# A change to a kernel

A Trainium2 kernel in Tile. Each change is traced through the code before it is run; then its result is given, and at the end why.

## The inputs

From the reference program:

~~~python
D_MODEL = 1024
BATCH = 1
SEQ = 1024
DEPTH = 2
N_MIXERS = 2
CONV_WIDTH = 31
HGRN_HEADS = 8
HGRN_DK = D_MODEL // HGRN_HEADS
HGRN_DV = D_MODEL // HGRN_HEADS
FORGET_DIM = HGRN_HEADS * HGRN_DK
CHUNK = 64
D_FF = 4 * D_MODEL
N_CONV_LAYERS = (DEPTH + 1) // 2
N_HGRN_LAYERS = DEPTH // 2
EPS = 1e-6
kernel_name = "hybrid_conformer_hgrn2_adaln_encoder"
_drawn_inputs = setup_inputs
def setup_inputs(seed: int = 0) -> dict:
    key = jax.random.key(seed)
    ks = jax.random.split(key, 20)
    f32 = jnp.float32
    D = D_MODEL
    def nrm(k, shape, scale):
        return jax.random.normal(k, shape, f32) * scale
    return {
        "x": nrm(ks[0], (BATCH, SEQ, D), 1.0),
        "c": nrm(ks[1], (BATCH, D), 1.0),
        "norm1_g": 1.0 + nrm(ks[2], (DEPTH, D), 0.05),
        "norm2_g": 1.0 + nrm(ks[3], (DEPTH, D), 0.05),
        "ada_w": nrm(ks[4], (DEPTH, D, 6 * D), 0.5 * D ** -0.5),
        "ada_b": nrm(ks[5], (DEPTH, 6 * D), 0.01),
        "mlp_w1": nrm(ks[6], (DEPTH, D, D_FF), D ** -0.5),
        "mlp_w2": nrm(ks[7], (DEPTH, D_FF, D), D_FF ** -0.5),
        "conv_w_in": nrm(ks[8], (N_CONV_LAYERS, D, 2 * D), D ** -0.5),
        "conv_dw_w": nrm(ks[9], (N_CONV_LAYERS, CONV_WIDTH, D), CONV_WIDTH ** -0.5),
        "conv_dw_b": nrm(ks[10], (N_CONV_LAYERS, D), 0.01),
        "conv_ln_g": 1.0 + nrm(ks[11], (N_CONV_LAYERS, D), 0.05),
        "conv_ln_b": nrm(ks[12], (N_CONV_LAYERS, D), 0.01),
        "conv_w_out": nrm(ks[13], (N_CONV_LAYERS, D, D), D ** -0.5),
        "hgrn_w_in": nrm(ks[14], (N_HGRN_LAYERS, D, 5 * D), D ** -0.5),
        "hgrn_lb_logits": nrm(ks[15], (DEPTH, FORGET_DIM), 0.5),
        "hgrn_gn_g": 1.0 + nrm(ks[16], (N_HGRN_LAYERS, D), 0.05),
        "hgrn_w_out": nrm(ks[17], (N_HGRN_LAYERS, D, D), D ** -0.5),
        "final_g": 1.0 + nrm(ks[18], (D,), 0.05),
    }
def setup_inputs(seed=0):
    import zlib
    import numpy as np
    out = dict(_drawn_inputs(seed))
    spreads = {}
    factors = {'norm1_g': 3.638,
     'conv_dw_b': 8.0,
     'conv_ln_g': 4.896,
     'conv_ln_b': 8.0,
     'hgrn_lb_logits': 6.935,
     'hgrn_gn_g': 6.413}
    for name, (base, spread) in spreads.items():
        noise = np.random.default_rng([zlib.crc32(name.encode()), seed]).standard_normal(out[name].shape)
        drawn = base * np.exp(spread * noise) if base else spread * noise
        out[name] = __import__('jax').numpy.asarray(drawn.astype(out[name].dtype))
    for name, factor in factors.items():
        out[name] = (out[name] * factor).astype(out[name].dtype)
    return out
~~~

## The kernel

This version passes the check below. Parts that the changes do not touch are left out, as marked.

~~~python
import itertools
import concourse.bass as bass
import numpy as np
from concourse import mybir
F32 = mybir.dt.float32
F32R = mybir.dt.float32r
U8 = mybir.dt.uint8
I32 = mybir.dt.int32
AF = mybir.ActivationFunctionType
ALU = mybir.AluOpType
P = 128
D = 1024
T = 1024
NB = D // P
H = 512
NH = 8
FF = 4 * D
FC = 4
NCHUNK = FF // P // FC
# ... lines 20 to 22 left out
UW = T // 2 + PAD
EPS = 1e-6
C = 128
NC = T // C
LEVELS = [1, 2, 4, 8, 16, 32, 64]
GATES = [[], [0], [], [1], [], [2], [], [3], [4, 5, 6, 7]]
QUOTA = [5] + [17] * 7 + [5, 10, 10, 10, 10, 10, 13]
NORM = 3
VSPLIT = 72
AT = [(1, 0, 8), (2, 0, 5), (2, 0, 6)]
# ... lines 33 to 41 stand in the diff
ADA_PE = [(0, 2)]
_VECS = [("c", 8), ("norm1_g", 16), ("norm2_g", 16), ("conv_dw_b", 8), ("conv_ln_g", 8), ("conv_ln_b", 8),
         ("hgrn_lb_logits", 16), ("hgrn_gn_g", 8), ("final_g", 8)]
VOFF = {}
_o = 0
for _n, _c in _VECS:
# ... lines 48 to 50 left out
class K:
    def __init__(self, tc, ins, out):
        self.tc, self.nc, self.ins, self.out = tc, tc.nc, ins, out
        self.uid = self.ndg = 0
        self.pin = self.pins = self.stay = False
        self.turn = {"acc": 0, "aux": 0}
        self.pq = self.kept = None
    def nm(self, s):
        self.uid += 1
        return f"{s}_{self.uid}"
    def t512(self, s="t"):
        return self.tp.tile([P, H], F32, tag="t", name=self.nm(s))
    def bank(self, tag):
        self.turn[tag] = (self.turn[tag] + 1) % 4
        pool = self.pq if self.pq is not None and self.turn[tag] == 3 else self.pp
        return pool.tile([P, H], F32, tag=tag, name=self.nm(tag))
    def acc(self):
        return self.bank("acc")
    def aux(self):
        return self.bank("aux")
# ... lines 71 to 148 stand in the diff
        for k in range(n):
            hi, lo = acts[k][:, 0], acts[k][:, 1]
            wh, wl = (t[:, cols] for t in w[k])
            if among and k in among:
                among[k]()
            m = self.nc.tensor.matmul(ps, wh, hi, start=(k == 0), stop=False)
            if among and k in among:
                self.tc.keep_in_program_order(m)
            self.nc.tensor.matmul(ps, wh, lo, start=False, stop=False)
            self.nc.tensor.matmul(ps, wl, hi, start=False, stop=(k == n - 1))
    def mm3_paced(self, ps, w, acts, swap=False):
        n = len(acts)
        for k in range(n):
            hi, lo = acts[k] if swap else (acts[k][:, 0], acts[k][:, 1])
            wh, wl = w[k]
            for i, (a, b) in enumerate(((wh, hi), (wh, lo), (wl, hi))):
                m = self.nc.tensor.matmul(ps, a, b, start=(k == 0 and i == 0), stop=(k == n - 1 and i == 2))
                if self.pin or self.pins and k + i == 0:
# ... lines 167 to 169 left out
    def split(self, dst, src, eng=None):
        self.nc.scalar.copy(out=dst[:, 0], in_=src)
        return (eng or self.nc.vector).tensor_tensor(out=dst[:, 1], in0=src, in1=dst[:, 0].bitcast(F32),
                                                     op=ALU.subtract)
    def setup(self):
# ... lines 175 to 187 left out
        self.mod = cp.tile([P, 2, 6, NB], F32, name="mod")
        self.AB = cp.tile([P, 2, 2, NB], F32, name="AB")
# ... lines 190 to 193 left out
    def V(self, name, layer=0):
# ... lines 195 to 204 left out
    def load_masks(self):
        nc = self.nc
        self.masks = self.cp.tile([P, len(LEVELS), P], U8, name="masks")
        st = self.ada_tile(2)[:, 0:len(LEVELS) * P]
        nc.sync.dma_start(out=st, in_=self.ins["masks"])
        nc.scalar.copy(out=self.masks.rearrange("p l t -> p (l t)"), in_=st)
    def lower_bounds(self):
        nc, cp = self.nc, self.cp
        l0, l1 = self.V("hgrn_lb_logits", 0), self.V("hgrn_lb_logits", 1)
        w = cp.tile([P, 5, NB], F32, name="lbw")
        e = w[:, 0:2]
        nc.vector.tensor_tensor(out=w[:, 2], in0=l0, in1=l1, op=ALU.max)
        nc.vector.tensor_tensor(out=w[:, 0], in0=l0, in1=w[:, 2], op=ALU.subtract)
        nc.vector.tensor_tensor(out=w[:, 1], in0=l1, in1=w[:, 2], op=ALU.subtract)
        nc.scalar.activation(out=e, in_=e, func=AF.Exp)
        nc.vector.tensor_tensor(out=w[:, 2], in0=w[:, 0], in1=w[:, 1], op=ALU.add)
        nc.vector.reciprocal(out=w[:, 2], in_=w[:, 2])
        nc.vector.tensor_tensor(out=w[:, 0], in0=w[:, 0], in1=w[:, 2], op=ALU.mult)
        nc.vector.tensor_tensor(out=w[:, 1], in0=w[:, 1], in1=w[:, 2], op=ALU.mult)
        nc.vector.tensor_tensor(out=w[:, 1], in0=w[:, 0], in1=w[:, 1], op=ALU.add)
        nc.vector.tensor_tensor(out=w[:, 3], in0=w[:, 1], in1=w[:, 0], op=ALU.subtract)
# ... lines 226 to 231 stand in the diff
    def cond_rows(self, bufs):
        nc = self.nc
        out = self.sp.tile([P, D], F32, tag="cond", name=self.nm("cond"), bufs=1) if bufs else self.ada_tile(bufs)
        if self.kept is not None:
            nc.sync.dma_start(out=out, in_=self.kept.broadcast_to([P, D]))
            return out
        self.kept = self.dp.tile([1, D], F32, name="kept")
        for s in range(2):
            c, v = (self.t512(t)[0:1] for t in ("c", "silu"))
            nc.sync.dma_start(out=c, in_=self.ins["c"][:, self.hs(s)])
            nc.scalar.activation(out=v, in_=c, func=AF.Sigmoid)
            nc.vector.tensor_tensor(out=v, in0=c, in1=v, op=ALU.mult)
            ps = self.aux()
            nc.tensor.matmul(ps, self.ones_m[0:1], v, start=True, stop=True)
            nc.scalar.copy(out=out[:, self.hs(s)], in_=ps)
        nc.sync.dma_start(out=self.kept, in_=out[0:1])
        return out
    def ada(self, layer, part, cond, tile, eng="vector", late=False):
        nc = self.nc
        for b in range(NB):
            if layer == part == 0 and b == NB - 1:
                eng = "vector"
            raw = tile()
# ... lines 255 to 277 left out
    def ada_pe(self, layer, part, steps):
        nc = self.nc
        w = self.ins["ada_w"].rearrange("(k p) n -> p k n", p=P)
        ps = [self.acc() for _ in range(2)]
        for k in range(NB):
            raw = self.hp.tile([P, D], F32, tag="h", name=self.nm("raw"))
# ... lines 284 to 291 left out
        rows = []
# ... lines 293 to 296 left out
        ps = self.aux()
        for b in range(NB):
            nc.tensor.matmul(ps[:, b:b + 1], rows[b], self.ones_c[0:1], start=True, stop=True)
        self.ada_done(layer, part, ps[:, 0:NB], 0, NB)
        yield
    def ada_done(self, layer, part, src, b, n, eng=None):
        nc = self.nc
        o = (layer * 6 + part) * NB + b
        m = self.mod[:, layer, part, b:b + n]
        eng = eng or nc.vector
        eng.tensor_tensor(out=m, in0=src, in1=self.adab[:, o:o + n], op=ALU.add)
        if part in (1, 4):
            g = self.V("norm1_g" if part == 1 else "norm2_g", layer)[:, b:b + n]
            ab = self.AB[:, layer, part // 4, b:b + n]
            if eng is nc.vector:
                eng.scalar_tensor_tensor(out=ab, in0=m, scalar=1.0, in1=g, op0=ALU.add, op1=ALU.mult)
            else:
                eng.tensor_tensor(out=ab, in0=m, in1=g, op=ALU.mult)
                eng.tensor_tensor(out=ab, in0=ab, in1=g, op=ALU.add)
    def adas(self, items, bufs):
# ... lines 317 to 322 stand in the diff
        nc = self.nc
        ri = r.bitcast(I32)
        nc.vector.tensor_scalar(out=ri, in0=v.bitcast(I32), scalar1=1, scalar2=None, op0=ALU.logical_shift_right)
        nc.vector.tensor_scalar(out=ri, in0=ri, scalar1=-1, scalar2=0x5f3759df, op0=ALU.mult, op1=ALU.add)
        for _ in range(3):
            nc.vector.tensor_tensor(out=q, in0=r, in1=r, op=ALU.mult)
            nc.vector.scalar_tensor_tensor(out=q, in0=v, scalar=-0.5, in1=q, op0=ALU.mult, op1=ALU.mult)
            nc.vector.scalar_tensor_tensor(out=r, in0=q, scalar=1.5, in1=r, op0=ALU.add, op1=ALU.mult)
    def newton(self, ps, n=4):
        w = self.rp.tile([P, 3, 8], F32, tag="r", name=self.nm("rw"))
        v, r, q = (w[:, i, 0:n] for i in range(3))
        self.nc.vector.tensor_scalar(out=v, in0=ps[:, 0:n], scalar1=EPS, scalar2=None, op0=ALU.add)
        self.newton_rsqrt(r, v, q)
        return r
    def spread(self, r):
        nc = self.nc
        n = r.shape[-1]
# ... lines 340 to 346 left out
    def token_sums(self, ps, sq, pin=False):
# ... lines 348 to 352 left out
    def sumsq(self, srcs, npool=0, late=False):
# ... lines 354 to 356 left out
        for i in sorted(range(len(srcs)), key=lambda i: (i % n, i)):
# ... lines 358 to 362 left out
            eng, acc = (nc.vector, a) if i < n else (nc.gpsimd, pa)
# ... lines 364 to 372 left out
    def hs(self, s):
        return s if isinstance(s, slice) else slice(s * H, (s + 1) * H)
    def stages(self, srcs, npool=0, ps=None):
        st = {}
        acc = None
        n = srcs[0].shape[-1]
        for i, x in enumerate(srcs):
            sq = self.qp.tile([P, H], F32, tag="sq", name=self.nm("sq"))[:, 0:n]
            self.nc.scalar.activation(out=sq, in_=x, func=AF.Square)
            if i:
                eng = self.nc.gpsimd if i < npool else self.nc.vector
                eng.tensor_tensor(out=acc, in0=acc, in1=sq, op=ALU.add)
            else:
                acc = sq
        def sums():
            st["ps"] = self.aux() if ps is None else ps
            self.token_sums(st["ps"], acc, True)
# ... lines 390 to 401 stand in the diff
    def mod_scale(self, layer, n, s, b, r):
        t = self.t512("h")
        i = self.nc.vector.scalar_tensor_tensor(out=t, in0=self.x[b][:, self.hs(s)],
                                                scalar=self.AB[:, layer, n, b:b + 1], in1=r, op0=ALU.mult, op1=ALU.mult)
        return t, i
    def mod_split(self, layer, n, b, t):
        shift = self.gcol(layer, 3 * n, b)
        h = self.hp.tile([P, 2, H], F32R, tag="h", name=self.nm("h"))
        self.nc.scalar.activation(out=h[:, 0], in_=t, func=AF.Identity, bias=shift)
        i = self.nc.vector.scalar_tensor_tensor(out=h[:, 1], in0=t, scalar=shift, in1=h[:, 0].bitcast(F32),
                                                op0=ALU.add, op1=ALU.subtract)
        return h, i
    def mod_split_pool(self, layer, n, s, b, r):
        nc = self.nc
        h = self.hp.tile([P, 2, H], F32R, tag="h", name=self.nm("h"))
        t = self.t512("h")
        nc.vector.scalar_tensor_tensor(out=t, in0=self.x[b][:, self.hs(s)], scalar=self.AB[:, layer, n, b:b + 1],
                                       in1=r, op0=ALU.mult, op1=ALU.mult)
        nc.scalar.activation(out=t, in_=t, func=AF.Identity, bias=self.gcol(layer, 3 * n, b))
        nc.scalar.copy(out=h[:, 0], in_=t)
        nc.gpsimd.tensor_tensor(out=h[:, 1], in0=t, in1=h[:, 0].bitcast(F32), op=ALU.subtract)
        return h
    def norm_mod(self, layer, n, s, r):
        ts, res = [], []
        for b in range(NB + 2):
            if b < NB:
                t, i = self.mod_scale(layer, n, s, b, r)
                ts.append(t)
                if b:
                    self.tc.keep_in_program_order(i)
            if b >= 2:
                h, i = self.mod_split(layer, n, b - 2, ts[b - 2])
# ... lines 434 to 439 stand in the diff
            if s:
                self.tc.keep_in_program_order(i)
    def start(self):
        nc = self.nc
        cond = self.cond_rows(AW)
        for s in range(2):
            self.load_x(s)
        ps = self.aux()
        for s in range(2):
            sums, _, _ = self.stages(self.xs(s), ps=ps[:, 4 * s:])
            sums()
        r = self.newton(ps, 8)
        rs = [self.spread(r[:, 4 * s:4 * s + 4]) for s in range(2)]
# ... lines 453 to 455 left out
        def block(b):
            for s in range(2):
                if s:
                    h[s].append(self.mod_split_pool(0, 0, s, b, rs[s]))
                else:
                    t, _ = self.mod_scale(0, 0, s, b, rs[s])
# ... lines 462 to 477 left out
    def conv_in(self, b, h):
        nc, sp = self.nc, self.sp
# ... lines 480 to 498 left out
    def conv_pe(self, b, u):
        nc, sp = self.nc, self.sp
        n0, n1, late = TAPS[b]
        banks = []
        for x, w, lo, hi, more in ((u[:, 2], self.dws[:, b], 0, n0, late), (u[:, 0], self.dw[:, b, 0::2], n1, NE, 0)):
# ... lines 504 to 513 left out
    def conv_taps(self, b, u, banks, mus, ada):
        nc, sp = self.nc, self.sp
# ... lines 516 to 529 left out
        for out, x, w, n, lo, hi in ((g, u[:, 1], wo, H + 1, 0, NE - 1), (pp, u[:, 2], ws, H, n0, NE)):
# ... lines 531 to 542 left out
        bias = self.V("conv_dw_b")[:, b:b + 1]
# ... lines 544 to 558 left out
        nc.scalar.copy(out=m, in_=mu)
# ... lines 560 to 567 left out
        ps = self.aux()
# ... lines 569 to 575 left out
        for _ in ada or ():
            pass
        return r
    def conv_swish(self, ys, r, s):
        nc = self.nc
        z, ts = [], []
        pin = lambda i: self.tc.keep_in_program_order(i) if not s else None
        def scale(b):
            i = nc.vector.scalar_tensor_tensor(out=ys[b], in0=ys[b], scalar=self.V("conv_ln_g")[:, b:b + 1], in1=r,
                                               op0=ALU.mult, op1=ALU.mult)
            if b:
                pin(i)
            t = self.t512("sg")
            nc.scalar.activation(out=t, in_=ys[b], func=AF.Sigmoid, bias=self.V("conv_ln_b")[:, b:b + 1])
            ts.append(t)
# ... lines 591 to 593 left out
        def split(b):
            z.append(self.hp.tile([P, 2, H], F32R, tag="h", name=self.nm("z")))
            i = self.split(z[b], ts[b], nc.gpsimd if s else None)
            pin(i)
        for b in range(NB + 2):
            for n, f in enumerate((scale, swish, split)):
# ... lines 600 to 602 left out
    def conv_layer(self, h):
        nc, tc = self.nc, self.tc
        with tc.tile_pool(name="y", bufs=2 * NB) as self.yp:
            Y = [[], []]
            with tc.tile_pool(name="conv", bufs=3) as self.sp:
                u = None
                for u in self.conv_in(0, h):
                    pass
                mus = [self.mu.tile([P, H], F32, tag="mu", name=self.nm("mu")) for _ in range(2)]
                for b in range(NB):
# ... lines 613 to 619 stand in the diff
                    for ys, y in zip(Y, self.conv_taps(b, u, ac, mus, sc2 if b == NB - 1 else None)):
                        ys.append(y)
                    u = un
                self.conv_center(Y[0], mus[0], 0)
                next(sc2)
            with tc.tile_pool(name="convout", bufs=6) as self.sp:
# ... lines 626 to 632 stand in the diff
                tile = lambda: self.ada_tile(0)
                g4 = self.ada(0, 4, cond, tile, "gpsimd")
                z = [self.conv_swish(Y[0], r, 0)]
                r = self.conv_rms(Y[1], late=True)
                self.out_proj("co", z, 0, 0, step=lambda: next(g4, None))
                self.stay = False
                z.append(self.conv_swish(Y[1], r, 1))
                for _ in self.ada(0, 3, self.cond_rows(0), tile, "gpsimd"):
# ... lines 641 to 669 stand in the diff
            n = slice(s.start - half * H, s.stop - half * H) if isinstance(s, slice) else slice(0, H)
            acts = [ring[ch * FC + k, half][:, :, n] for k in range(FC)]
            for m in range(2):
# ... lines 673 to 688 stand in the diff
        for i, (done, part) in enumerate(zip(parts, parts[1:])):
            sums, spread, st = self.stages(self.xs(done))
            sk = SK[layer + i]
            for q in range(4):
                group(NCHUNK - 1, q, part, 3, {sk[0][1]: {sk[0][2]: sums}} if q == sk[0][0] else
                      {sk[1][1]: {sk[1][2]: spread}} if q == sk[1][0] else {})
                if q == sk[1][0]:
                    mid(done, st["r"])
    def hgrn_in(self, hd, h, out, among={}):
        nc = self.nc
        sp = self.sp
        col = slice(hd, hd + 1)
        def proj(part, s):
            ps = self.acc()
            w = self.weights(("hi", hd, part))
            for i, _ in enumerate(self.mm3_paced(ps, w, h[s])):
                f = among.get((part, s, i))
# ... lines 706 to 711 left out
        KK = [sp.tile([P, T], F32, tag="k4", name=self.nm("K"), bufs=5) for _ in range(2)]
# ... lines 713 to 739 left out
        out.update(F=F, KK=KK, QQ=QQ, q=q, ks=ks)
# ... lines 741 to 760 left out
    def scan(self, hd, e):
        nc, sp = self.nc, self.sp
        F, KK, QQ, q, ks, V = (e[n] for n in ("F", "KK", "QQ", "q", "ks", "V"))
        V = V[hd % 2]
# ... lines 765 to 773 left out
        A, B = KK
        dec = [(F[0], 0), (F[1], 0)]
        for li, c in enumerate(LEVELS):
# ... lines 777 to 791 left out
            N = sp.tile([P, T], F32, tag="k4", name=self.nm("K"), bufs=5)
# ... lines 793 to 804 left out
            A = N
# ... lines 806 to 821 left out
            else:
                src = lambda j: self.view(dec[0][0], dec[0][1] + j, [[2 * nb, 2], [2, nb]])
# ... lines 824 to 837 left out
        def states(d, grp, kt):
            S = (Sf, Sb)[d]
            at = lambda n: S[:, n % 4] if d == 0 else S[:, n]
# ... lines 841 to 852 left out
        def output(g):
            ps = self.aux()
            for j in range(4):
                n = 4 * g + j
                cs = slice(n * C, (n + 1) * C)
                o = ps[:, j * C:(j + 1) * C]
                mm = [(ST[:, cs], V[:, n])]
                if n > 0:
                    mm.append((QQ[:, 1, cs], Sf[:, n % 4]))
                if n < NC - 1:
                    mm.append((QQ[:, 0, cs], Sb[:, n]))
                for i, (a, b) in enumerate(mm):
                    nc.tensor.matmul(o, a, b, start=(i == 0), stop=(i == len(mm) - 1))
            out = self.O[hd][:, self.hs(g)]
            nc.scalar.copy(out=out, in_=ps)
            for j in range(4):
                c = slice(j * C, (j + 1) * C)
                nc.scalar.activation(out=ps[:, c], in_=out[:, c], func=AF.Square,
                                     accum_out=var[:, 4 * g + j:4 * g + j + 1])
            v = var[:, 4 * g:4 * g + 4]
            nc.vector.tensor_scalar(out=v, in0=v, scalar1=1.0 / P, scalar2=EPS, op0=ALU.mult, op1=ALU.add)
# ... lines 874 to 894 left out
        w = self.rp.tile([P, 2, NC], F32, tag="hw", name=self.nm("hw"), bufs=2)
# ... lines 896 to 907 left out
    def gate(self, hd, h):
        nc = self.nc
        w = self.weights(("hi", hd, 4))
        for s in range(2):
# ... lines 912 to 915 left out
            first = (hd, s) not in self.begun
# ... lines 917 to 931 left out
        for i, _ in enumerate(scan):
# ... lines 933 to 935 left out
    def hgrn_layer(self, h):
# ... lines 937 to 941 left out
        for hd in range(NH + 1):
            e = {}
            if hd < NH:
                self.M.append(self.xp.tile([P, T], F32, tag="x", name=self.nm("m")))
            if hd:
                self.O.append(self.M[hd] if hd < NH else
                              self.sp.tile([P, T], F32, tag="e4", name=self.nm("o"), bufs=3))
# ... lines 949 to 979 left out
    def finish(self, s, r=None, npool=NB):
        nc = self.nc
        if r is None:
            sums, spread, st = self.stages(self.xs(s))
# ... lines 984 to 987 left out
        xs = self.xs(s)
# ... lines 989 to 1000 left out
    def build(self):
        tc, nc = self.tc, self.nc
        self.plan()
        with tc.tile_pool(name="cp", bufs=1) as self.cp, tc.tile_pool(name="xp", bufs=NB) as self.xp, \
                tc.tile_pool(name="hp", bufs=2 * NB) as self.hp, tc.tile_pool(name="wp", bufs=3) as self.wp, \
                tc.tile_pool(name="tp", bufs=5) as self.tp, tc.tile_pool(name="rp", bufs=4) as self.rp, \
                tc.tile_pool(name="dp", bufs=1, space=bass.MemoryType.DRAM) as self.dp:
            self.x = [self.xp.tile([P, T], F32, tag="x", name=self.nm("x")) for _ in range(NB)]
            with tc.tile_pool(name="pp", bufs=3, space=bass.MemoryType.PSUM) as self.pp:
                self.squares(True)
                with tc.tile_pool(name="mu", bufs=2, space=bass.MemoryType.PSUM) as self.mu:
                    with tc.tile_pool(name="start", bufs=AW) as self.sp:
# ... lines 1013 to 1016 left out
                with tc.tile_pool(name="pq", bufs=1, space=bass.MemoryType.PSUM) as self.pq:
                    self.rest(z)
    def squares(self, on):
        if on:
            self.qpool = self.tc.tile_pool(name="sq", bufs=3)
            self.qp = self.qpool.__enter__()
        else:
# ... lines 1024 to 1041 stand in the diff
            assert next(gen, None) is None
        self.squares(False)
        self.part2(h2)
    def part2(self, h2):
        tc, nc = self.tc, self.nc
        spill = [self.dp.tile([P, T], F32, name=f"spill{b}") for b in range(NB)]
        for b in range(NB):
            nc.sync.dma_start(out=spill[b], in_=self.x[b])
        with tc.tile_pool(name="hgrn", bufs=2) as self.sp:
            z = self.hgrn_layer(h2)
        self.squares(True)
# ... lines 1053 to 1063 stand in the diff
def _arrays(inputs):
    a = {n: np.ascontiguousarray(inputs[n]) for n in _INS}
    cols = lambda v: np.ascontiguousarray(np.asarray(v).reshape(-1, P).T)
    a["x"] = np.ascontiguousarray(np.asarray(inputs["x"]).reshape(T, D).T)
    a["c"] = np.asarray(inputs["c"]).reshape(1, D)
    a["vecs"] = np.concatenate([cols(inputs[n]) for n, _ in _VECS], axis=1)
# ... lines 1070 to 1075 left out
    s, t = np.arange(P)[:, None], np.arange(P)[None, :]
    x = s ^ t
    a["masks"] = np.concatenate([((x >= c) & (x < 2 * c)).astype(np.float32) for c in LEVELS], axis=1)
    a["ident"] = np.eye(P, dtype=np.float32)
    return a
def kernel(**inputs):
# ... lines 1082 to 1088 stand in the diff
    out = nc.dram_tensor("out", (D, T), F32, kind="ExternalOutput").ap()
    with _tile.TileContext(nc, schedule_with_timeline_sim=True) as tc:
        K(tc, aps, out).build()
    r = _run(nc, [{f"in_{n}": a for n, a in arrays.items()}], core_ids=[0])
    return np.ascontiguousarray(r.results[0]["out"].T).reshape(1, T, D)
~~~

## The check

Each version is built for the chip and then run in the instruction-level simulator with its race detector on. The run must end, and the outputs must be finite and agree with the reference within bounds. A version can fail by a data race, a semaphore race, a deadlock, NaN or inf, wrong values, a read of memory that it has not written, or a refusal by the build. The simulator fills memory that was never written with NaN and refuses most reads of bytes that still belong to an earlier tile. Tile gives a tile its slot at its first write; tiles of one tag take their slots in the order in which the code first writes them, while other ready work may be reordered; a deadlock over slots is found when the kernel is built.

## Change 1, to the kernel above

~~~diff
--- before.py
+++ after.py
@@ -33,9 +33,13 @@
 TAPS = [(2, 16, 0)] * 6 + [(3, 16, 5), (16, 13, 0)]
 CPOOL = (5, 6, 7)
 OA = [(0, 4), (1, 2), (1, 3)]
-OB = [(0, 3), (1, 2), (1, 3)]
+OB = [(0, 1, 3), (1, 1, 2), (1, 1, 3)]
 SK = [[(0, 1, 2), (2, 0, 0)], [(1, 1, 0), (3, 1, 0)], [(1, 0, 0), (3, 0, 0)]]
+NPAIR = FF // P // 2
+KH = NB // 2
+ORDER = [1, 2, 5, 6, 3, 7, 4]
 EARLY = 2
+KEEP = 3
 QT = 256
 AW = 12
 PW = [("ci", 0, 0), ("ci", 0, 1), ("co", 3), ("co", 4)]
@@ -71,78 +75,120 @@
     def plan(self):
         i = self.ins
         L = []
-        col = lambda w, n: w[:, n * P:(n + 1) * P].rearrange("(k p) n -> p k n", p=P)
-        w_in, w_out = i["conv_w_in"][0], i["conv_w_out"][0]
+        rows = lambda w: w.rearrange("(k p) n -> p k n", p=P)
+        col = lambda w, n: rows(w[:, n * P:(n + 1) * P])
+        w_in = i["conv_w_in"][0]
+        def out(key, w):
+            for b in range(NB):
+                L.append(((key, b), [col(w, b)], "std" if b >= NB - KEEP else "spill"))
+            for b in range(NB - KEEP - 1, -1, -1):
+                L.append(((key, b, "again"), [], "again"))
         for b in range(NB):
-            L.append((("ci", b, 0), col(w_in, b)))
-            L.append((("ci", b, 1), col(w_in, NB + b)))
-        for b in range(NB):
-            L.append((("co", b), col(w_out, b)))
+            L.append((("ci", b, 0), [col(w_in, b)], "std"))
+            L.append((("ci", b, 1), [col(w_in, NB + b)], "std"))
+        out("co", i["conv_w_out"][0])
         for l in range(2):
             if l == 1:
                 hw = i["hgrn_w_in"][0]
                 for h in range(NH + 1):
                     for part in (1, 2, 0):
                         if h < NH:
-                            L.append((("hi", h, part), col(hw, part * NB + h)))
+                            L.append((("hi", h, part), [col(hw, part * NB + h)], "std"))
                     for k in range(2 if h < NH and h % 2 == 0 else 0):
                         c = 3 * D + h * P
-                        L.append((("hv", h, k), hw[k * H:(k + 1) * H, c:c + 2 * P].rearrange("(k p) n -> p k n", p=P)))
+                        L.append((("hv", h, k), [rows(hw[k * H:(k + 1) * H, c:c + 2 * P])], "std"))
                     for g in GATES[h]:
-                        L.append((("hi", g, 4), col(hw, 4 * NB + g)))
-                for b in range(NB):
-                    L.append((("ho", b), col(i["hgrn_w_out"][0], b)))
+                        L.append((("hi", g, 4), [col(hw, 4 * NB + g)], "std"))
+                out("ho", i["hgrn_w_out"][0])
             w1, w2 = i["mlp_w1"][l], i["mlp_w2"][l]
-            def second(ch):
+            for p in range(NPAIR):
+                c = slice(2 * p * P, (2 * p + 2) * P)
+                L.append((("w1", l, p), [rows(w1[k * KH * P:(k + 1) * KH * P, c]) for k in range(2)], "pair"))
+            for ch in range(NCHUNK):
                 for q in range(4):
-                    L.append((("w2", l, ch, q),
-                              w2[ch * FC * P:(ch + 1) * FC * P, q * 256:(q + 1) * 256].rearrange(
-                                  "(k p) n -> p k n", p=P)))
-            for ob in range(NCHUNK * FC):
-                L.append((("w1", l, ob), col(w1, ob)))
-                if ob % FC == 0 and ob > 0:
-                    second(ob // FC - 1)
-            second(NCHUNK - 1)
+                    L.append((("w2", l, ch, q), [rows(w2[ch * FC * P:(ch + 1) * FC * P, q * 256:(q + 1) * 256])],
+                              "std"))
         self.wlist = L
-        self.extra = {("ho", b): ("sp", "a", 1) for b in range(3, NB)}
-        self.extra.update({("w2", l, NCHUNK - 1, 3): ("sp", "a", 1) for l in range(2)})
-        self.extra.update({("co", b): ("sp", "a", 1) if b < 6 else ("yp", "y", 2) for b in range(3, NB)})
-        self.wnext = 0
-        self.raws = []
+        self.windex = {e[0]: j for j, e in enumerate(L)}
+        self.extra = {("co", b): ("sp", "a") for b in (3, 4)}
+        self.wnext = self.fnext = 0
+        self.raws = {}
         self.wready = {}
+        self.wdram = {}
+    def raw(self):
+        return self.wp.tile([P, 1024], F32, tag="raw", name=self.nm("raw"), bufs=4)
     def fetch(self, upto):
-        while self.wnext + len(self.raws) <= min(upto, len(self.wlist) - 1):
-            ap = self.wlist[self.wnext + len(self.raws)][1]
-            raw = self.wp.tile([P, 1024], F32, tag="raw", name=self.nm("raw"), bufs=2)
-            self.nc.sync.dma_start(out=raw.rearrange("p (k n) -> p k n", n=ap.shape[-1]), in_=ap)
-            self.raws.append(raw)
+        while self.fnext <= min(upto, len(self.wlist) - 1):
+            key, aps, _ = self.wlist[self.fnext]
+            self.raws[key] = []
+            for ap in aps:
+                raw = self.raw()
+                self.nc.sync.dma_start(out=raw.rearrange("p (k n) -> p k n", n=ap.shape[-1]), in_=ap)
+                self.raws[key].append(raw)
+            self.fnext += 1
     def prep(self, upto):
-        nc = self.nc
         while self.wnext <= min(upto, len(self.wlist) - 1):
             self.fetch(self.wnext)
-            key, ap = self.wlist[self.wnext]
-            raw = self.raws.pop(0)
-            n = ap.shape[-1]
-            pool, tag, m = self.extra.get(key, ("wp", None, 1))
-            pool = getattr(self, pool)
-            parts = []
-            for i in range(m):
-                c = slice(i * 1024 // m, (i + 1) * 1024 // m)
-                wh, wl = (pool.tile([P, 1024 // m], F32R, tag=tag or t, name=self.nm(t)) for t in ("wh", "wl"))
-                i = nc.scalar.copy(out=wh, in_=raw[:, c])
-                if self.stay:
-                    self.tc.keep_in_program_order(i)
-                eng = nc.gpsimd if key in PW else nc.vector
-                i = eng.tensor_tensor(out=wl, in0=raw[:, c], in1=wh.bitcast(F32), op=ALU.subtract)
-                if self.stay and eng is nc.gpsimd:
-                    self.tc.keep_in_program_order(i)
-                parts += [(wh[:, k * n:(k + 1) * n], wl[:, k * n:(k + 1) * n]) for k in range(1024 // m // n)]
-            self.wready[key] = parts
+            key, aps, kind = self.wlist[self.wnext]
+            raws = self.raws.pop(key)
+            self.wready[key] = {"std": self.prep_std, "spill": self.prep_std, "again": self.prep_again,
+                                "pair": self.prep_pair}[kind](key, aps, raws, kind)
             self.wnext += 1
+    def wtiles(self, key):
+        pool, tag = self.extra.get(key, ("wp", "w"))
+        bufs = {} if key in self.extra else {"bufs": 6}
+        return [getattr(self, pool).tile([P, 1024], F32R, tag=tag, name=self.nm(t), **bufs) for t in ("wh", "wl")]
+    def prep_std(self, key, aps, raws, kind):
+        nc = self.nc
+        raw = raws[0]
+        n = aps[0].shape[-1]
+        wh, wl = self.wtiles(key)
+        i = nc.scalar.copy(out=wh, in_=raw)
+        if self.stay:
+            self.tc.keep_in_program_order(i)
+        eng = nc.gpsimd if key in PW else nc.vector
+        i = eng.tensor_tensor(out=wl, in0=raw, in1=wh.bitcast(F32), op=ALU.subtract)
+        if self.stay and eng is nc.gpsimd:
+            self.tc.keep_in_program_order(i)
+        if kind == "spill":
+            self.wdram[key] = [self.dp.tile([P, 1024], F32, tag=t, name=t) for t in (self.nm("wd"), self.nm("wd"))]
+            for d, w in zip(self.wdram[key], (wh, wl)):
+                nc.sync.dma_start(out=d, in_=w.bitcast(F32))
+        return [(wh[:, k * n:(k + 1) * n], wl[:, k * n:(k + 1) * n]) for k in range(1024 // n)]
+    def prep_again(self, key, aps, raws, kind):
+        w = self.wtiles(key)
+        for t, d in zip(w, self.wdram[key[:2]]):
+            self.nc.sync.dma_start(out=t.bitcast(F32), in_=d)
+        return [tuple(t[:, k * P:(k + 1) * P] for t in w) for k in range(NB)]
+    def prep_pair(self, key, aps, raws, kind):
+        nc = self.nc
+        r1, r2 = (r.rearrange("p (k n) -> p k n", n=2 * P) for r in raws)
+        a11, a21, a12, a22 = (r[:, :, j * P:(j + 1) * P] for r in (r1, r2) for j in range(2))
+        s1 = self.wp.tile([P, KH, P], F32, tag="s1", name=self.nm("s1"), bufs=1)
+        ops = {}
+        def split(i, a):
+            w = self.wp.tile([P, 2, KH * P], F32R, tag="w", name=self.nm("wp"), bufs=6)
+            hi, lo = (w[:, j].rearrange("p (k n) -> p k n", n=P) for j in range(2))
+            nc.scalar.copy(out=hi, in_=a)
+            nc.vector.tensor_tensor(out=lo, in0=a, in1=hi.bitcast(F32), op=ALU.subtract)
+            ops[i] = w
+        def add(out, a, b, op=ALU.subtract):
+            nc.gpsimd.tensor_tensor(out=out, in0=a, in1=b, op=op)
+        split(1, a11)
+        split(2, a12)
+        add(s1, a21, a22, ALU.add)
+        add(a21, a11, a21)
+        split(5, s1)
+        add(a11, s1, a11)
+        split(6, a11)
+        add(a12, a12, a11)
+        split(3, a12)
+        split(7, a21)
+        split(4, a22)
+        return ops
     def weights(self, key, ahead=2):
-        i = next(j for j, (k, _) in enumerate(self.wlist) if k == key)
         if ahead:
-            self.prep(i + ahead)
+            self.prep(self.windex[key] + ahead)
         return self.wready[key]
     def mm3(self, ps, w, cols, acts, among=None):
         n = len(acts)
@@ -226,6 +272,8 @@
         nc.vector.tensor_scalar(out=w[:, 4], in0=w[:, 3], scalar1=-1.0, scalar2=1.0, op0=ALU.mult, op1=ALU.add)
         self.lb, self.lbc = w[:, 3], w[:, 4]
     def ada_tile(self, bufs):
+        if bufs == "raw":
+            return self.raw()
         if bufs:
             return self.sp.tile([P, D], F32, tag="aw", name=self.nm("aw"), bufs=bufs)
         return self.hp.tile([P, D], F32, tag="h", name=self.nm("aw"))
@@ -317,6 +365,7 @@
         cond = self.cond_rows(bufs)
         for layer, part in items:
             yield from self.ada(layer, part, cond, lambda: self.ada_tile(bufs), "gpsimd", True)
+        yield
     def gcol(self, layer, part, b):
         return self.mod[:, layer, part, b:b + 1]
     def newton_rsqrt(self, r, v, q):
@@ -390,12 +439,11 @@
         def spread():
             st["r"] = self.spread(self.newton(st["ps"], n // P))
         return sums, spread, st
-    def norm_among(self, layer, n, s, h, at):
+    def norm_among(self, layer, s, B, at):
         sums, spread, st = self.stages(self.xs(s))
-        h.append(None)
         out = {}
-        for (b, k), f in zip(at, (sums, spread, lambda: h.__setitem__(s, self.norm_mod(layer, n, s, st["r"])))):
-            out.setdefault(b, {})[k] = f
+        for (*b, k), f in zip(at, (sums, spread, lambda: self.mlp_norm(layer, s, st["r"], B))):
+            out.setdefault(tuple(b), {})[k] = f
         return out
     def xs(self, s):
         return [self.x[b][:, self.hs(s)] for b in range(NB)]
@@ -434,6 +482,65 @@
                 self.tc.keep_in_program_order(i)
                 res.append(h)
         return res
+    def pieces(self, pool, tag, bufs):
+        t = [pool.tile([P, 2, H], F32, tag=tag, name=self.nm("ts"), bufs=bufs) for _ in range(KH // 2)]
+        return [t[k // 2][:, k % 2] for k in range(KH)]
+    def mlp_norm(self, layer, s, r, B):
+        nc, sp = self.nc, self.sp
+        pin = self.tc.keep_in_program_order
+        shift = self.mod[:, layer, 3]
+        sh1, sh2 = ([shift[:, j * KH + k:j * KH + k + 1] for k in range(KH)] for j in range(2))
+        def scale(j, dst):
+            for k in range(KH):
+                b = j * KH + k
+                i = nc.vector.scalar_tensor_tensor(out=dst[k], in0=self.x[b][:, self.hs(s)],
+                                                   scalar=self.AB[:, layer, 1, b:b + 1], in1=r,
+                                                   op0=ALU.mult, op1=ALU.mult)
+                if b:
+                    pin(i)
+            return dst
+        def split(src, shifts, pool, tag, bufs=None):
+            res = []
+            more = {"bufs": bufs} if bufs else {}
+            for k in range(KH):
+                h = pool.tile([P, 2, H], F32R, tag=tag, name=self.nm("h"), **more)
+                hi = h[:, 0].bitcast(F32)
+                if shifts is None:
+                    nc.scalar.copy(out=h[:, 0], in_=src[k])
+                    i = nc.vector.tensor_tensor(out=h[:, 1], in0=src[k], in1=hi, op=ALU.subtract)
+                else:
+                    nc.scalar.activation(out=h[:, 0], in_=src[k], func=AF.Identity, bias=shifts[k])
+                    i = nc.vector.scalar_tensor_tensor(out=h[:, 1], in0=src[k], scalar=shifts[k], in1=hi,
+                                                       op0=ALU.add, op1=ALU.subtract)
+                pin(i)
+                res.append(h)
+            return res
+        if s == 0:
+            t21 = [sp.tile([P, H], F32, tag="c", name=self.nm("ts"), bufs=KH) for _ in range(KH)]
+            self.t11 = scale(0, self.pieces(sp, "hx", 12))
+            B[1] = split(self.t11, sh1, self.hp, "h")
+            self.t21 = scale(1, t21)
+            B[2] = split(self.t21, sh2, self.hp, "h")
+            return
+        d = self.rp.tile([P, KH], F32, tag="dsh", name=self.nm("dsh"), bufs=1)
+        nc.vector.tensor_tensor(out=d, in0=shift[:, KH:], in1=shift[:, 0:KH], op=ALU.subtract)
+        t11, t21 = self.t11, self.t21
+        def sub(out, a, b, eng=nc.vector):
+            for k in range(KH):
+                i = eng.tensor_tensor(out=out[k], in0=a[k], in1=b[k], op=ALU.subtract)
+                if eng is nc.vector:
+                    pin(i)
+        t12 = scale(0, self.pieces(sp, "hx", 12))
+        sub(t11, t12, t11)
+        B[5] = split(t11, None, self.hp, "h")
+        t22 = scale(1, self.pieces(sp, "hx", 12))
+        sub(t11, t22, t11)
+        B[6] = split(t11, sh2, self.hp, "h")
+        sub(t12, t22, t12, nc.gpsimd)
+        B[3] = split(t22, sh2, sp, "hx", 12)
+        sub(t21, t21, t11, nc.gpsimd)
+        B[7] = split(t12, [d[:, k:k + 1] for k in range(KH)], sp, "hx", 12)
+        B[4] = split(t21, None, sp, "hx", 12)
     def load_x(self, s):
         for b in range(NB):
             i = self.nc.sync.dma_start(out=self.x[b][:, self.hs(s)], in_=self.ins["x"][b * P:(b + 1) * P, self.hs(s)])
@@ -613,7 +720,7 @@
                     nxt = self.conv_in(b + 1, h) if b + 1 < NB else iter(())
                     un = next(nxt, None)
                     if b == NB - 1:
-                        self.prep(next(i for i, (k, _) in enumerate(self.wlist) if k[0] == "co") + 2)
+                        self.prep(self.windex["co", 0] + 2)
                         sc2 = self.ada_pe(0, 2, (0, 1, 6))
                     ac = self.conv_pe(b, u)
                     next(nxt, None)
@@ -626,7 +733,7 @@
                 def mid():
                     self.conv_center(Y[1], mus[1], 1)
                     self.stay = True
-                    self.prep(next(i for i, (k, _) in enumerate(self.wlist) if k[0] == "co") + 4)
+                    self.prep(self.windex["co", 0] + 4)
                 r = self.conv_rms(Y[0], sc2, mid)
                 self.load_x(1)
                 cond = self.cond_rows(0)
@@ -641,29 +748,79 @@
                     pass
         return z
     def out_proj(self, key, z, layer, s, step=lambda: None, among={}):
-        for b in range(NB):
-            w = self.weights((key, b), 3 if s == 0 else 0)
+        for n in range(NB):
+            b = NB - 1 - n if s else n
+            w = self.weights((key, b, "again") if s and n >= KEEP else (key, b), 0 if s and n < KEEP else 3)
             ps = self.acc()
-            self.mm3(ps, w, slice(0, P), z[s], among.get(b))
+            self.mm3(ps, w, slice(0, P), z[s], among.get((n,)))
             self.residual(ps, layer, 2, b, s)
             step()
-    def mlp(self, layer, h, mid=None, step=lambda: None, among={}):
+    def hidden(self, layer, B, step=lambda: None, among={}):
+        nc = self.nc
+        A = [self.dp.tile([P, T], F32, tag=t, name=t) for t in (self.nm("hid") for _ in range(2 * NPAIR))]
+        st = {}
+        def evict(ps):
+            e = self.t512("e")
+            nc.scalar.copy(out=e, in_=ps)
+            return e
+        def put(o, s, ps, e):
+            c = self.sp.tile([P, H], F32, tag="c", name=self.nm("c"), bufs=KH)
+            nc.vector.tensor_tensor(out=c, in0=ps, in1=e, op=ALU.add)
+            nc.vector.scalar_tensor_tensor(out=c, in0=c, scalar=0.0, in1=c, op0=ALU.max, op1=ALU.mult)
+            nc.sync.dma_start(out=A[o][:, self.hs(s)], in_=c)
+        def product(p, i):
+            W = self.weights(("w1", layer, p), 1)
+            d = st.setdefault(p, {})
+            if i in (1, 5):
+                d["bank", i] = self.acc()
+            elif i in (2, 4):
+                d["bank", i] = self.aux()
+            ps = d["bank", {6: 1, 7: 1, 3: 5}.get(i, i)]
+            f = among.get((p, i), {})
+            for k in range(KH):
+                wh, wl = (W[i][:, j, k * P:(k + 1) * P] for j in range(2))
+                hi, lo = B[i][k][:, 0], B[i][k][:, 1]
+                if k in f:
+                    f[k]()
+                m = nc.tensor.matmul(ps, wh, hi, start=(k == 0 and i not in (3, 6, 7)), stop=False,
+                                     skip_group_check=True)
+                if k in f:
+                    self.tc.keep_in_program_order(m)
+                nc.tensor.matmul(ps, wh, lo, start=False, stop=False, skip_group_check=True)
+                nc.tensor.matmul(ps, wl, hi, start=False, stop=(k == KH - 1), skip_group_check=True)
+            o = 2 * p
+            if i in (1, 5, 6, 7):
+                d["e", i] = evict(ps)
+            if i == 2:
+                put(o, 0, ps, d["e", 1])
+            elif i == 3:
+                put(o, 1, ps, d["e", 6])
+            elif i == 7:
+                put(o + 1, 1, ps, d["e", 5])
+            elif i == 4:
+                put(o + 1, 0, ps, d["e", 7])
+                step()
+        for p in range(EARLY):
+            for i in ORDER[:2]:
+                product(p, i)
+        for i in ORDER[2:]:
+            for p in range(EARLY):
+                product(p, i)
+        for p in range(EARLY, NPAIR):
+            for i in ORDER:
+                product(p, i)
+        return A
+    def output(self, layer, A, mid, step=lambda: None):
         nc = self.nc
         ring = {}
-        def first(ob, halves=(0, 1)):
-            w = self.weights(("w1", layer, ob))
-            for s in halves:
-                ps = self.acc()
-                self.mm3(ps, w, slice(0, P), h[s], None if s else among.get(ob))
-                r = self.t512("r")
-                nc.scalar.activation(out=r, in_=ps, func=AF.Relu)
-                a = self.sp.tile([P, 2, H], F32R, tag="a", name=self.nm("a"))
-                nc.scalar.activation(out=a[:, 0], in_=r, func=AF.Square)
-                nc.vector.scalar_tensor_tensor(out=r, in0=ps, scalar=0.0, in1=r, op0=ALU.max, op1=ALU.mult)
-                nc.vector.tensor_tensor(out=a[:, 1], in0=r, in1=a[:, 0].bitcast(F32), op=ALU.subtract)
-                ring[ob, s] = a
-            if s:
-                step()
+        def load(ob):
+            a = self.sp.tile([P, T], F32, tag="ar", name=self.nm("ar"), bufs=2)
+            nc.sync.dma_start(out=a, in_=A[ob])
+            for s in range(2):
+                pool, tag = (self.hp, "h") if ob < FC else (self.sp, "a")
+                t = pool.tile([P, 2, H], F32R, tag=tag, name=self.nm("a"))
+                self.split(t, a[:, self.hs(s)])
+                ring[ob, s] = t
         def group(ch, q, s, ahead=2, among={}):
             w = self.weights(("w2", layer, ch, q), ahead)
             half = s.start // H if isinstance(s, slice) else s
@@ -673,16 +830,14 @@
                 ps = self.acc()[:, 0:n.stop - n.start]
                 self.mm3(ps, w, slice(m * P, (m + 1) * P), acts, among.get(m))
                 self.residual(ps, layer, 5, 2 * q + m, s)
-        for s in range(2):
-            for ob in range(EARLY):
-                first(ob, (s,))
-        for ob in range(EARLY, NCHUNK * FC):
-            first(ob)
-            if ob % FC == 0 and ob > 0:
-                for q in range(4):
-                    for s in range(2):
-                        group(ob // FC - 1, q, s)
-                    step()
+        for ob in range(FC):
+            load(ob)
+        for ch in range(NCHUNK - 1):
+            for q in range(4):
+                load((ch + 1) * FC + q)
+                for s in range(2):
+                    group(ch, q, s)
+                step()
         parts = [0, 1] if layer == 0 else [0, slice(H, H + QT), slice(H + QT, T)]
         for q in range(4):
             group(NCHUNK - 1, q, parts[0], 3)
@@ -1024,18 +1179,20 @@
             self.qpool.__exit__(None, None, None)
     def rest(self, z):
         tc, nc = self.tc, self.nc
+        B = {}
+        with tc.tile_pool(name="hidden0", bufs=1) as self.sp:
+            self.lower_bounds()
+            gen = self.adas([(0, 5)], "raw")
+            self.out_proj("co", z, 0, 1, among=self.norm_among(0, 0, B, OA))
+            A = self.hidden(0, B, lambda: next(gen, None), self.norm_among(0, 1, B, OB))
         with tc.tile_pool(name="mlp0", bufs=10) as self.sp:
-            self.lower_bounds()
-            h, h2 = [], []
-            gen = self.adas([(0, 5), (1, 1), (1, 0), (1, 2), (1, 4), (1, 3), (1, 5)], 2)
-            self.out_proj("co", z, 0, 1, among=self.norm_among(0, 1, 0, h, OA))
-            m = self.norm_among(0, 1, 1, h, OB)
-            calls = itertools.count()
+            gen = self.adas([(1, 1), (1, 0), (1, 2), (1, 4), (1, 3), (1, 5)], 2)
+            h2 = []
+            self.load_masks()
             def step():
-                for _ in range(2 if next(calls) < FC else 1):
+                for _ in range(2):
                     next(gen, None)
-            self.load_masks()
-            self.mlp(0, h, mid=lambda s, r: h2.append(self.norm_mod(1, 0, s, r)), step=step, among=m)
+            self.output(0, A, lambda s, r: h2.append(self.norm_mod(1, 0, s, r)), step)
             *self.last, st = self.stages(self.xs(1), 5)
             h2.append(None)
             self.late = lambda: h2.__setitem__(1, self.norm_mod(1, 0, 1, st["r"]))
@@ -1053,11 +1210,13 @@
         self.x = [self.xp.tile([P, T], F32, tag="x", name=self.nm("x")) for _ in range(NB)]
         for b in range(NB):
             nc.sync.dma_start(out=self.x[b], in_=spill[b])
+        B = {}
+        with tc.tile_pool(name="hidden1", bufs=1) as self.sp:
+            self.out_proj("ho", z, 1, 0)
+            self.out_proj("ho", z, 1, 1, among=self.norm_among(1, 0, B, OA))
+            A = self.hidden(1, B, among=self.norm_among(1, 1, B, OB))
         with tc.tile_pool(name="mlp1", bufs=10) as self.sp:
-            h = []
-            self.out_proj("ho", z, 1, 0)
-            self.out_proj("ho", z, 1, 1, among=self.norm_among(1, 1, 0, h, OA))
-            self.mlp(1, h, mid=self.finish, among=self.norm_among(1, 1, 1, h, OB))
+            self.output(1, A, self.finish)
             self.finish(slice(H + QT, T), npool=3)
         self.squares(False)
 _INS = ["mlp_w1", "mlp_w2", "conv_w_in", "conv_w_out", "hgrn_w_in", "hgrn_w_out"]
@@ -1082,7 +1241,7 @@
     import concourse.bacc as _bacc
     import concourse.tile as _tile
     from concourse.bass_utils import run_bass_kernel_spmd as _run
-    nc = _bacc.Bacc("TRN2", target_bir_lowering=False, num_devices=1)
+    nc = _bacc.Bacc("TRN2", target_bir_lowering=False, num_devices=1, dynamic_dma_scratch_size=1024)
     arrays = _arrays(inputs)
     aps = {n: nc.dram_tensor(f"in_{n}", a.shape, mybir.dt.from_np(a.dtype), kind="ExternalInput").ap()
            for n, a in arrays.items()}
~~~

### Trace

1. Hunks in order.
- Constants: `OB` becomes triples; `NPAIR` = 16, `KH` = 4, `ORDER`, `KEEP = 3` are added.
- `plan`: three-field entries, "again" entries, paired `w1`; `w2` is listed chunk by chunk; `extra` shrinks to `("co",3)`, `("co",4)`.
- Weight preparation: `raw` bufs 4; one tag `"w"` bufs 6 in `wp`; `s1` bufs 1; DRAM tiles `wdram`; seven split operands per `w1` pair.
- `ada_tile("raw")`, an extra `yield`, and `norm_among` keyed by tuples.
- `pieces`/`mlp_norm`: tags `hx` (12), `c` (4), `h`, `dsh`.
- Conv prefetch indices use `windex`; `out_proj` runs s=1 in reverse.
- `mlp` is divided into `hidden` (PSUM acc/aux, DRAM `A`) and `output` (`ar`, `a`, `h`, `w2` groups).
- `rest`/`part2` open new pools; the DMA scratch becomes 1024.

2. Is the seven-product algebra right? In `prep_pair`, `a11, a21, a12, a22` take r1/r2 as the two K halves and j as the output block. The gpsimd operations give s1=a21+a22, a21←a11−a21, a11←s1−a11, a12←a12−a11. In `mlp_norm`, t11←t12−t11 (shift cancels), t11←t22−t11 (shift sh2), t12←t22−t12 (shift `d` = sh2−sh1), and t21←t21−t11 (shift cancels). Call the products P1..P7. Output (o,0) is P1+P2. Bank 1 then holds P1+P6, evicted as e6; bank 5 holds P5+P3, and adding e6 gives (o,1). Bank 1 gains P7, and adding e5 gives (o+1,1). P4 has its sign reversed by B21−T2, so `put(o + 1, 0, ps, d["e", 7])` adds where Winograd subtracts. The values agree.

3. Do bits survive the evictions? `start=(k == 0 and i not in (3, 6, 7))` leaves the bits set in banks 1 and 5. The PSUM page of the Trainium skill states that a matmul without `first_mm` adds where the bit is set, and that ScalarE and VectorE accesses do not change bits. Four acc banks are live for p=0,1, and there are 3 in `pp` plus 1 in `pq`. The count closes.

4. Can seven `w` tiles per pair pass through six slots? First-write order is p0: 1,2,5,6,3,7,4, then p1 the same. Use order is 01,02,11,12,05,15,06,16,03,13,07,17,04,14. Tile 7 (p0's 4) needs one release, tile 8 (p1's 1) two: 01,02. Tile 9 needs three: 11. Tile 10 needs four: 12. Tile 11 needs 05, tile 12 needs 15, tile 13 needs 06, tile 14 needs 16. Each release precedes the need. Later pairs consume in write order. Closed.

5. Does `c` block? `t21` takes all four slots of `c`, and `put` for p0 wants one before `mlp_norm` for s=1 is traced. That put waits until `B[4]` has read t21. Would pinned vector work of `mlp_norm` wait for the put? The old kernel traced preparation of `w1` block 3 (three `wl` slots, block 0 held for s=1) before the pinned norm that block 0's s=1 product needed, and it passed; the pin therefore does not wait for every earlier unpinned vector operation. For `hx`: 6 temporary tiles plus 4 for B[3] are 10; B[7] takes 2 plus t22's 2; B[4] takes t11's 2 and t12's 2. Twelve suffice.

6. The `h` tag: z[1] has 8 and B[1], B[2] have 8, which is 16. B[5], B[6] reuse z[1]'s 8. Closed.

7. The "again" path: at s=0, b=5..7 request again 4,3,2 while co 5,6,7 occupy six `w` slots. Those three are read at s=1, n=0..2, with no dependence on again tiles, so the DMAs get slots then. `self.wdram[key[:2]]` was written in `prep_std` under the same key. Closed.

8. Last `w2` chunk. `output` keeps these lines: `for q in range(4): group(NCHUNK - 1, q, parts[0], 3)`, followed by a loop that calls `group(NCHUNK - 1, q, part, 3, ...)` for the same four keys. `weights` returns `self.wready[key]`, so each of q=0..3 must stay resident from its part-0 read to its part-1 read. Each key makes two `[P, 1024]` tiles through `wtiles`: 8 tiles. Tag `"w"` has `"bufs": 6`. The removed line `self.extra.update({("w2", l, NCHUNK - 1, 3): ("sp", "a", 1) for l in range(2)})` used to put q=3 elsewhere; the new `extra` names only `co`. Thus q=0,1,2 fill the six slots and q=3's `wh` waits for a release.

9. Could a release come by reordering part 1 before q=3 of part 0? A release of q=0 needs both its part-1 products. For layer 0 `SK[0]` is `[(0, 1, 2), (2, 0, 0)]`: at q=0, m=1, k=2 it calls `sums`, and then `keep_in_program_order(m)` holds the matmul. `sums` reads squares of every x block of half 0, including blocks 6 and 7, whose residual comes from q=3 part 0. That is the missing weight.

10. Could q=1 or q=2 go first instead? Each group writes two consecutive `acc` banks. At most one of two consecutive turns is the `pq` one, so q=3 part 0 has at least one tile in `pp`, and every part-1 group also has at least one. Tiles of one tag are first written in code order, so those `pp` tiles come after q=3's. Every part-1 group therefore waits for q=3's product, and none of q=0,1,2 can be released. The wait is a cycle: q=3 weight slot → part-1 reads of an earlier q → `acc` order → q=3 product → q=3 weight.

11. Remaining places. `A` is written by DMA in `put` and read by `load` as the same tiles. `load` for ob<4 takes 8 `h` slots after the B tiles end; the later 8 per chunk go to tag `a`, 10 bufs, and drain as groups finish. Space in `hidden0`: hx 48 KiB, c 8, cond 4, hp 64, xp 32, wp 42, tp 10, sq 6 give 214 KiB, with `cp` and `rp` partly unprinted. The total cannot be formed, though the smaller scratch leaves about 223 KiB.

12. The arithmetic, PSUM accumulation, seven-tile rotation and spill path close. The one certain fault is eight resident `w2` tiles in six slots, met in layer 0's `output` on every schedule and found when slots are assigned at the build. A space refusal is only possible. The forecast is a deadlock.

Verdict before the run: it deadlocks (chance of passing: 6 in 100).

### Result

The version deadlocked.

~~~text
DeadlockException: Deadlock detected!
Tile wh_1190_7722 (needed by I-7724, InstTensorCopy from kernel.py::146) is waiting for a slot of tag 'w' of pool 'wp' (bufs=6); all of that tag's slots are held by wh_1170_7584, wh_1180_7654, wh_1187_7716, wl_1171_7585, wl_1181_7655, wl_1188_7717.
Tile raw_1264_8147 (needed by I-8148, InstDMACopy from kernel.py::126) is waiting for a slot of tag 'raw' of pool 'wp' (bufs=4); all of that tag's slots are held by raw_1189_7720, raw_1194_7754, raw_1199_7788, raw_1204_7822.
Tile acc_1226_7977 (needed by I-7978, InstMatmult from kernel.py::200) is waiting for a slot of tag 'acc' of pool 'pq' (bufs=1); all of that tag's slots are held by acc_1218_7893.
If the tiles on a line above must be live at the same time, raise bufs= for their tag or give some of them another tag.
  line 1249, in kernel: with _tile.TileContext(nc, schedule_with_timeline_sim=True) as tc:
~~~

## Trying a fix

Step 8 found this fault. `wh_1190_7722` is q=3's tile of the last `w2` chunk; the six tiles holding tag `w` are the `wh`/`wl` pairs of q=0, 1 and 2. The dropped `extra` entry set it off. Restoring it in `sp` tag `a` adds no bytes and serves both layers.

~~~diff
--- before.py
+++ after.py
@@ -112,4 +112,5 @@
         self.windex = {e[0]: j for j, e in enumerate(L)}
         self.extra = {("co", b): ("sp", "a") for b in (3, 4)}
+        self.extra.update({("w2", l, NCHUNK - 1, 3): ("sp", "a") for l in range(2)})
         self.wnext = self.fnext = 0
         self.raws = {}
~~~

Tag `w` then holds exactly six resident tiles. The last chunk's eight `a` activations plus q=3's two tiles make ten, the pool's default, and chunk 6 releases its slots without waiting for them. Both shapes take 4 KiB per partition, so space is unchanged. The later `hi` weights wait for part 1 only. The remaining risk is a fault that the deadlock hid, in the HGRN layer, in layer 1's `hidden`, or in races and values never reached. Chance of passing: 66 in 100.

The patched version passed the check.

The run confirms that the restored route ends the slot deadlock, and that the patched version meets every part of this check; it was not run on a chip. The patch cures the fault. It gives up the two spare `a` slots in the last chunk, so q=3's tiles wait there for chunk 6's activations. Eight slots for tag `w` would also hold the eight tiles, at 8 KiB more per partition. That was not run, and step 11's figures leave only about 9 KiB in `hidden0` for the growth, `cp` and `rp` together, so no run shows that it fits.

## Why change 1 failed

A tile's slot is free only after its last reader, and tiles of one tag take slots in code order. When the keys' tiles outnumber `bufs`, a second pass over resident keys frees their slots in time only if it can run before the first pass ends. Here it cannot, because its `acc` tiles in `pp` are first written after q=3's, and q=3's product lacks its weight. The rule is the check's statement of slot assignment, and the runs bear it out. Before the change, these lines were protected by the same `extra` entry, beside three `wh` and three `wl` slots.

On a chip. The build stops while the instructions are being ordered, so no program exists and nothing reaches a chip.

The trace in hindsight. The forecast was right. Step 8 decided it, and steps 9 and 10 closed the escape through reordering. Step 5 rested on inference from the old kernel about pins, and step 11's total partly on left-out `cp` and `rp` lines. The patched version passes with the `hx`, `c` and `w` counts unchanged, which settles those slot and space doubts. It also leaves the product code of step 2 unchanged, and its values agree with the reference within the bounds.

To carry over. When separate weight tags are merged or an entry of an overflow table is dropped, count the tiles that must survive from a first pass over the keys to a second pass, and compare with `bufs`. Then check whether the second pass can finish its reads of some key before the first one ends.
